# A change to a kernel

A Trainium2 kernel in Tile. Each change is traced through the code before it is run; then its result is given, and at the end why.

## The inputs

From the reference program:

~~~python
D_MODEL = 1024
BATCH = 1
SEQ = 2048
DEPTH = 2
HEAD_DIM = 64
N_HEADS = D_MODEL // HEAD_DIM
MEM_LEN = 256
MEM_HEADS = 4
SB_HEADS = (N_HEADS - MEM_HEADS) // 2
DIFF_HEADS = (N_HEADS - MEM_HEADS) // 2
DIFF_QK_DIM = HEAD_DIM // 2
DIFF_V_DIM = 2 * DIFF_QK_DIM
SWA_Q_HEADS = N_HEADS - MEM_HEADS
SWA_KV_HEADS = SWA_Q_HEADS // 4
SWA_GROUP = SWA_Q_HEADS // SWA_KV_HEADS
WINDOW = 128
BLOCK = 128
ROPE_THETA = 500000.0
ROPE_FRACTION = 4
MIX_WIDTH = N_HEADS * HEAD_DIM
DEEPNORM_ALPHA = (2 * DEPTH) ** 0.25
DEEPNORM_BETA = (8 * DEPTH) ** -0.25
LN_EPS = 1e-5
NEG_BIG = -1e30
N_EVEN = (DEPTH + 1) // 2
N_ODD = DEPTH // 2
EVEN_WIDTHS = (SB_HEADS * HEAD_DIM, SB_HEADS * HEAD_DIM, SB_HEADS * HEAD_DIM,
               DIFF_HEADS * 2 * DIFF_QK_DIM, DIFF_HEADS * 2 * DIFF_QK_DIM, DIFF_HEADS * DIFF_V_DIM,
               MEM_HEADS * HEAD_DIM, MIX_WIDTH)
EVEN_VALUE_SLOTS = (2, 5)
ODD_VALUE_SLOTS = (2,)
EVEN_IN = sum(EVEN_WIDTHS)
ODD_IN = sum(ODD_WIDTHS)
def setup_inputs(seed: int = 0) -> dict:
    key = jax.random.key(seed)
    ks = jax.random.split(key, 16)
    def nrm(k, shape, std):
        return std * jax.random.normal(k, shape, jnp.float32)
    fan = D_MODEL ** -0.5
    x = nrm(ks[0], (BATCH, SEQ, D_MODEL), 1.0)
    mem = nrm(ks[1], (BATCH, MEM_LEN, D_MODEL), 1.0)
    offsets = jax.random.randint(ks[2], (BATCH, 1), 0, 4096, dtype=jnp.int32)
    positions = offsets + jnp.arange(SEQ, dtype=jnp.int32)[None, :]
    memkv_scale = jnp.concatenate([jnp.ones((MEM_HEADS * HEAD_DIM,), jnp.float32),
                                   jnp.full((MEM_HEADS * HEAD_DIM,), DEEPNORM_BETA, jnp.float32)])
    out_std = MIX_WIDTH ** -0.5 * DEEPNORM_BETA
    return {
        'x': x,
        'mem': mem,
        'positions': positions,
        'w_in_even': nrm(ks[3], (N_EVEN, D_MODEL, EVEN_IN), fan) * _col_scale(EVEN_WIDTHS, EVEN_VALUE_SLOTS),
        'w_memkv_even': nrm(ks[4], (N_EVEN, D_MODEL, 2 * MEM_HEADS * HEAD_DIM), fan) * memkv_scale,
        'diff_lambda_even': nrm(ks[5], (N_EVEN, 4, DIFF_QK_DIM), 0.1),
        'diff_subln_even': 1.0 + nrm(ks[6], (N_EVEN, DIFF_V_DIM), 0.02),
        'w_out_even': nrm(ks[7], (N_EVEN, MIX_WIDTH, D_MODEL), out_std),
        'ln_g_even': 1.0 + nrm(ks[8], (N_EVEN, D_MODEL), 0.02),
        'ln_b_even': nrm(ks[9], (N_EVEN, D_MODEL), 0.02),
        'w_in_odd': nrm(ks[10], (N_ODD, D_MODEL, ODD_IN), fan) * _col_scale(ODD_WIDTHS, ODD_VALUE_SLOTS),
        'w_memkv_odd': nrm(ks[11], (N_ODD, D_MODEL, 2 * MEM_HEADS * HEAD_DIM), fan) * memkv_scale,
        'sinks_odd': nrm(ks[12], (N_ODD, SWA_Q_HEADS), 0.5),
        'w_out_odd': nrm(ks[13], (N_ODD, MIX_WIDTH, D_MODEL), out_std),
        'ln_g_odd': 1.0 + nrm(ks[14], (N_ODD, D_MODEL), 0.02),
        'ln_b_odd': nrm(ks[15], (N_ODD, D_MODEL), 0.02),
    }
def setup_inputs(seed=0):
    import zlib
    import numpy as np
    out = dict(_drawn_inputs(seed))
    spreads = {}
    factors = {'mem': 7.758,
     'w_memkv_even': 8.0,
     'diff_lambda_even': 8.0,
     'diff_subln_even': 8.0,
     'ln_g_even': 3.0,
     'ln_b_even': 2.848,
     'w_memkv_odd': 8.0,
     'sinks_odd': 64.0,
     'w_out_odd': 3.693,
     'ln_g_odd': 8.247,
     'ln_b_odd': 8.228}
    for name, (base, spread) in spreads.items():
        noise = np.random.default_rng([zlib.crc32(name.encode()), seed]).standard_normal(out[name].shape)
        drawn = base * np.exp(spread * noise) if base else spread * noise
        out[name] = jnp.asarray(drawn.astype(out[name].dtype))
    for name, factor in factors.items():
        out[name] = (out[name] * factor).astype(out[name].dtype)
    return out
~~~

## The kernel

This version passes the check below. Parts that the changes do not touch are left out, as marked.

~~~python
import math
from contextlib import ExitStack, contextmanager
import concourse.bass as bass
import concourse.tile as tile
from concourse import mybir
F32 = mybir.dt.float32
F32R = mybir.dt.float32r
BF16 = mybir.dt.bfloat16
I32 = mybir.dt.int32
AF = mybir.ActivationFunctionType
ALU = mybir.AluOpType
AX = mybir.AxisListType
S = 2048
D = 1024
P = 128
NB = S // P
TC = 512
NT = S // TC
NEG = -1e30
# ... lines 20 to 53 left out
class Net:
    def __init__(self, ctx, tc, ins, out):
# ... lines 56 to 59 left out
        self.sb = ctx.enter_context(tc.tile_pool(name="sb", bufs=1))
# ... lines 61 to 64 left out
    def nm(self, base):
        self.n += 1
        return f"{base}_{self.n}"
    @contextmanager
    def phase(self, bufs, banks, side="left"):
        with ExitStack() as ctx:
            layer = {k: (n, ctx.enter_context(self.tc.tile_pool(name=self.nm("p" + k), bufs=1, side=side, reuse_waits="tile")))
                     for k, n in bufs.items()}
            if banks:
                ps = ctx.enter_context(self.tc.tile_pool(name=self.nm("pp"), bufs=1, space=bass.MemoryType.PSUM, reuse_waits="tile"))
                layer.update({"ps" + k: (n, ps) for k, n in banks.items()})
            self.layers.append(layer)
            yield
            self.layers.remove(layer)
    def pool(self, tag):
        return next((layer[tag] for layer in reversed(self.layers) if tag in layer), None)
    def t(self, tag, dt=F32, shape=None):
        width = {"big": 2048, "wo": 1024, "row": 2176, "ex": 2048, "w": 1024, "rx": 1024, "gb": 1024, "kv": 2048}.get(tag, 512)
        n, pool = self.pool(tag)
        return pool.tile([P, width] if shape is None else shape, dt, tag=tag, bufs=n, name=self.nm(tag))
    def psum(self, tag, shape=None):
        n, pool = self.pool("ps" + tag)
        return pool.tile([P, 512] if shape is None else shape, F32, tag=tag, bufs=n, name=self.nm("ps" + tag))
    def tiny(self, w=8, dt=F32, tag="tiny", bufs=12):
        return self.sb.tile([P, w], dt, tag=tag, bufs=bufs, name=self.nm(tag))
# ... lines 90 to 93 left out
        k = self.turns.get(key, 0)
        self.turns[key] = k + 1
        return pattern[k % len(pattern)]
    def evac(self, out, in_, pattern="AV"):
        if self.turn(pattern, pattern) == "A":
            self.nc.scalar.copy(out, in_)
        else:
            self.nc.vector.tensor_copy(out, in_)
    def consts(self):
        nc, sb = self.nc, self.sb
        self.ident = sb.tile([P, P], F32, name="ident")
# ... lines 105 to 114 stand in the diff
        nc.vector.memset(self.halfpi, math.pi / 2)
        self.zero = sb.tile([P, 1], F32, name="zero")
        nc.vector.memset(self.zero, 0.0)
        self.mhalf = sb.tile([P, 8], F32, name="mhalf")
        nc.vector.memset(self.mhalf, -0.5)
        dl = self.t("c2")
        self.dma(dl[:, :128], self.i["dl"].partition_broadcast(P))
        pr = self.t("c2")[:, :64]
        dlv = dl[:, :128].rearrange("p (a b c) -> p a b c", a=2, b=2)
        nc.vector.tensor_mul(pr.rearrange("p (a c) -> p a c", a=2), dlv[:, :, 0, :], dlv[:, :, 1, :])
        sm = self.tiny(2)
# ... lines 126 to 128 left out
        self.nlam = sb.tile([P, 1], F32, name="nlam")
        nc.vector.tensor_sub(self.nlam, ex[:, 1:2], ex[:, 0:1])
        nc.vector.tensor_scalar_add(self.nlam, self.nlam, -LAMBDA_INIT)
        self.subg = sb.tile([P, 1], F32, name="subg")
# ... lines 133 to 136 left out
        self.nsink = sb.tile([P, 12], F32, name="nsink")
        self.dma(self.nsink, self.i["sinks"].partition_broadcast(P))
        nc.vector.tensor_scalar_mul(self.nsink, self.nsink, -1.0)
    def load_mask(self, k, place):
        t = self.t("c2")
        self.dma(t[:, :P], self.i["consts"][k])
        self.nc.vector.tensor_copy(self.mask[:, place * P:place * P + P], t[:, :P])
    def rope_tables(self, k, sink):
        nc = self.nc
        for t in range(NT):
            posi = self.t("c2", I32)
            self.dma(posi, self.i["pos"][t * TC:(t + 1) * TC].partition_broadcast(P))
            ang = self.t("c2")
            nc.vector.tensor_copy(ang, posi)
            nc.vector.tensor_scalar_mul(ang, ang, self.freq[:, k:k + 1])
            n = self.t("c2")
            nc.vector.tensor_scalar(n, ang, 1.0 / TWO_PI, MAGIC, ALU.mult, ALU.add)
            nc.vector.tensor_scalar_add(n, n, -MAGIC)
            for c in (C1, C2, C3):
                nc.vector.scalar_tensor_tensor(ang, n, -c, ang, ALU.mult, ALU.add)
# ... lines 157 to 164 left out
    def wtile_steps(self, src, n, eng):
        nc = self.nc
        raw = self.t("raw" if self.pool("raw") else "w", F32, [P, 1024])
        hi, lo = self.t("w", F32R), self.t("w", F32R)
        def fill(k):
            sl = slice(k * 1024 // n, (k + 1) * 1024 // n)
            self.dma(raw[:, sl], src[:, sl])
            nc.scalar.copy(hi[:, sl], raw[:, sl])
            eng.tensor_sub(lo[:, sl], raw[:, sl], hi[:, sl].bitcast(F32))
        return (tuple(x.rearrange("p (c f) -> p c f", c=8) for x in (hi, lo)), [lambda k=k: fill(k) for k in range(n)])
    def split(self, raw, tag):
        nc = self.nc
        hi, lo = self.t(tag, F32R), self.t(tag, F32R)
        nc.scalar.copy(hi, raw)
        nc.vector.tensor_sub(lo, raw, hi.bitcast(F32))
        return hi, lo
    def load_x(self, between):
        nc = self.nc
        self.xs = []
        for t in range(NT):
            row = []
            for h in range(2):
# ... lines 187 to 189 left out
                for c in range(0, 2048, n):
                    raw = self.t("w")[:, :n]
                    self.dma(raw, self.i["xT"][t, h, :, c:c + n])
                    nc.scalar.copy(hi[:, c:c + n], raw)
# ... lines 194 to 196 left out
                row.append((hi, lo))
            self.xs.append(row)
    def xpart(self, t, c, k, sl=slice(0, 512)):
        v = self.xs[t][c // 4][k].rearrange("p (c t) -> p c t", c=4)
        return v[:, c % 4, sl]
    def proj_t(self, w, t):
        return self.proj_side([w], t)[0]
    def proj_side(self, ws, t):
        out = [self.psum("mm") for _ in ws]
        for c in range(8):
            for ps, w in zip(out, ws):
                for k, (a, b) in enumerate(((0, 0), (0, 1), (1, 0))):
                    self.nc.tensor.matmul(ps, w[a][:, c, :], self.xpart(t, c, b), start=(c == k == 0), stop=(c == 7 and k == 2))
        return out
    def spill_parts(self, ps, dst, t, scale=None):
        nc = self.nc
        hi = self.t("c2", F32R)
        lo = self.t("c2", F32R)
        if scale is None:
            nc.scalar.copy(hi, ps)
            nc.vector.tensor_sub(lo, ps, hi.bitcast(F32))
        else:
            nc.scalar.mul(hi, ps, scale)
            nc.vector.scalar_tensor_tensor(lo, ps, scale, hi.bitcast(F32), ALU.mult, ALU.subtract)
        self.dma(dst[0, :, t * TC:(t + 1) * TC], hi)
        self.dma(dst[1, :, t * TC:(t + 1) * TC], lo)
    def rope(self, ps, cs, sn, shuf, t):
        nc = self.nc
        sl = slice(t * TC, (t + 1) * TC)
        q = self.t("c2")
        nc.scalar.copy(q, ps)
        sw = self.t("c2")
        nc.vector.stream_shuffle(sw, q, shuf)
        nc.gpsimd.tensor_mul(q, q, cs[:, sl])
        nc.vector.tensor_mul(sw, sw, sn[:, sl])
        nc.vector.tensor_add(q, q, sw)
        return q
    def layer1_proj(self):
# ... lines 235 to 268 left out
        for k, dst in enumerate((0, 1, self.sbq[1], self.sbk[1], self.sbq[2], self.sbk[2])):
            w = nxt
            for t in range(NT):
                ps = self.proj_t(w, t)
                if k < 2:
                    q = self.t("c2")
                    nc.scalar.mul(q, ps, 0.125)
                    for hh in range(2):
                        qs = self.t("c2", F32R)
# ... lines 278 to 294 left out
        for _ in side:
            pass
        self.nc = plain
        self.ropes = [[self.t("w") for _ in range(2)] for _ in range(2)]
# ... lines 299 to 302 left out
        for p in range(3):
            for base, dst in ((9, self.dfq), (12, self.dfk)):
                w = nxt
                for t in range(NT):
# ... lines 307 to 309 left out
                    hi = self.t("c2", F32R)
                    lo = self.t("c2", F32R)
                    nc.scalar.copy(hi, r)
# ... lines 313 to 317 left out
        for k, _ in enumerate(gates):
# ... lines 319 to 321 left out
    def rope_all(self):
        nc = self.nc
        def sink(dst):
            def store(t, ab, ang):
                nc.scalar.activation(ang, ang, AF.Sin)
                nc.scalar.activation(ab, ab, AF.Sin, bias=self.halfpi, scale=-1.0)
# ... lines 328 to 332 left out
    def vtile(self, g):
        wv = []
        for c in range(0, 8, 4):
            raw, hi, lo = self.t("w", F32, [P, 4, 256]), self.t("w", F32R, [P, 4, 256]), self.t("w", F32R, [P, 4, 256])
            self.dma(raw, self.i["wv"][g, :, c:c + 4, :])
            self.nc.scalar.copy(hi, raw)
            self.nc.gpsimd.tensor_sub(lo, raw, hi.bitcast(F32))
            wv.append((hi, lo))
        return wv
    def values(self, g, ws, side):
        nc = self.nc
        wv = ws[0]
        for b in range(NB):
            ps = self.psum("mm")
            k = 0
            for c in range(8):
                for x_, w_ in ((0, 0), (0, 1), (1, 0)):
                    lhs = self.xpart(b // 4, c, x_, slice((b % 4) * P, (b % 4 + 1) * P))
                    nc.tensor.matmul(ps[:, :256], lhs, wv[c // 4][w_][:, c % 4, :], start=(k == 0), stop=(k == 23))
                    k += 1
            v = self.t("c2")
# ... lines 354 to 359 left out
    def dup_parts(self, hi, lo, src, hh):
        nc = self.nc
        me, ot = slice(64 * hh, 64 * hh + 64), slice(64 - 64 * hh, 128 - 64 * hh)
        nc.scalar.copy(hi[me], src[me])
        nc.vector.tensor_sub(lo[me], src[me], hi[me].bitcast(F32))
        nc.scalar.copy(hi[ot], hi[me].bitcast(F32))
        nc.vector.tensor_copy(lo[ot], lo[me].bitcast(F32))
    def load_mem(self):
        mem = [self.t("w", F32, [P, 4, 256]) for _ in range(2)]
# ... lines 369 to 371 left out
    def memkv(self, W, mem, keep):
# ... lines 373 to 380 left out
        for f in range(4):
            yield
            w, nxt = nxt, load(f + 1) if f < 3 else None
            if f < 2:
                ps = self.psum("mm")
# ... lines 386 to 388 left out
                for hh in range(2):
                    h_ = m[:, hh] if keep else self.t("c2", F32R, [P, 2, 256])
# ... lines 391 to 393 left out
                mk.append(m)
            else:
                for b in range(2):
                    ps = self.psum("mm")
# ... lines 398 to 404 left out
    def tblocks(self, blocks, pattern="AV"):
        ps = self.psum("tp")
        n = len(blocks)
        for j, b in enumerate(blocks):
            self.nc.tensor.transpose(ps[:, j * P:(j + 1) * P], b, self.ident)
        o = self.t("wT" if self.pool("wT") else "c2")
        self.evac(o[:, :n * P], ps[:, :n * P], pattern)
        return o
    def softmax_pair(self, z, e, n0, sink=False):
        nc = self.nc
        nmx = self.tiny(2)
        nc.vector.reduce_max(nmx, z[:, :, n0:], axis=AX.X, negate=True)
        s = self.tiny(2)
        for hh in range(2):
            nc.scalar.activation(e[:, hh, n0:], z[:, hh, n0:], AF.Exp, bias=nmx[:, hh:hh + 1], accum_out=s[:, hh:hh + 1])
        r = self.tiny(2)
        nc.vector.reciprocal(r, s)
        if sink:
            nc.vector.memset(e[:, :, n0], 0.0)
        for hh in range(2):
            nc.vector.tensor_scalar_mul(e[:, hh, n0:], e[:, hh, n0:], r[:, hh:hh + 1])
    def mem_scores(self, qs, qcol, mk):
        z = self.psum("z", [P, 2, 256])
        for hh in range(2):
            for k in range(2):
                self.nc.tensor.matmul(z[:, hh, :], qs[:, hh, qcol], mk[:, hh, k, :], start=(k == 0), stop=(k == 1))
        e = self.t("e" if self.pool("e") else "c2", F32, [P, 2, 256])
# ... lines 432 to 435 left out
    def mem_values(self, wT, qcol, mv, pv):
        for b in range(2):
            for hh in range(2):
                self.nc.tensor.matmul(pv[64 * hh:64 * hh + 64, qcol], mv[:, b, 64 * hh:64 * hh + 64],
                                      wT[:, (2 * hh + b) * P:(2 * hh + b + 1) * P], start=(b == 0), stop=(b == 1))
    def mem_qb(self, qs, qcol, mk, mv, pv):
        self.mem_values(self.mem_turn(self.mem_scores(qs, qcol, mk)), qcol, mv, pv)
# ... lines 443 to 450 left out
    def load_sb(self, p):
        tag = "kd" if p == 1 else "kv"
        ks = [self.t(tag, F32R, [P, S]) for _ in range(2)]
        n = S if p else TC
        for lo in range(S - n, -1, -n):
# ... lines 456 to 461 left out
    def stick_breaking(self):
# ... lines 463 to 465 left out
        units = [(p, t, qi, c) for p, t in chunks for qi in range(3, -1, -1) for c in range(t, -1, -1)]
        kv, qs, sls, prs, zs, ws, wTs, pvs = {0: self.sb_first[:2]}, {(0, NT - 1): self.sb_first[2]}, {}, {}, {}, {}, {}, {}
        def begin(p, t):
# ... lines 469 to 474 left out
            if p == 2 and t == FT:
                self.fill = self.filler()
                steps.extend(next(self.fill))
                for f in steps[:4]:
                    f()
                del steps[:4]
# ... lines 481 to 484 left out
        def bounds(u):
            p, t, qi, c = u
            n = (4 * t + qi + 1) * P
            return n, c * 512, min(n, c * 512 + 512)
        def scores(u):
            p, t, qi, c = u
            n, lo, hi = bounds(u)
            m, diag, s0 = hi - lo, hi == n, int(lo == 0)
            if qi == 3 and c == t:
                begin(p, t)
            if c == t:
                prs[p, t, qi] = [self.t("row", F32, [P, 2048]) for _ in range(2)]
                for hh in range(2):
                    nc.gpsimd.memset(prs[p, t, qi][hh][:, n - 1:n], 1.0)
            z = self.psum("z", [P, 2, 512])
            for hh in range(2):
                for k in range(2):
# ... lines 502 to 508 stand in the diff
            n, lo, hi = bounds(u)
            m, s0, z = hi - lo, int(lo == 0), zs.pop(u)
            rest = self.t("s", F32, [P, 2, 512])
            self.nc.scalar.activation(rest[:, :, :m], z[:, :, :m], AF.Sigmoid, scale=-0.125)
            w = ws[u] = self.t("wb", F32, [P, 2, 512])
            self.nc.scalar.activation(w[:, :, :m], z[:, :, :m], AF.Sigmoid, scale=0.125)
            for hh in range(2):
                prr = prs[p, t, qi][hh]
                self.nc.vector.tensor_tensor_scan(
                    prr[:, lo + s0 - 1:hi - 1][:, ::-1], rest[:, hh, s0:m][:, ::-1], zero.to_broadcast([P, m - s0]),
                    prr[:, hi - 1:hi], ALU.mult, ALU.add)
# ... lines 520 to 524 left out
        def values(u):
            p, t, qi, c = u
            n, lo, hi = bounds(u)
            if qi == 3 and c == t:
                pvs[p, t] = self.psum("pv")
            pv, wT, nj = pvs[p, t], wTs.pop(u), (hi - lo) // P
            for j in range(nj):
                for hh in range(2):
                    self.nc.tensor.matmul(pv[64 * hh:64 * hh + 64, qi * P:(qi + 1) * P], kv[p][1][:, 4 * c + j, 64 * hh:64 * hh + 64],
                                          wT[hh][:, j * P:(j + 1) * P], start=(hi == n and j == 0), stop=(c == 0 and j == nj - 1))
            if qi == 0 and c == 0:
                mt = self.t("c2")
                self.nc.vector.tensor_mul(mt, pvs.pop((p, t)), sls.pop((p, t)))
                self.dma(self.m1[p, :, t * TC:(t + 1) * TC], mt, nc.scalar if p == 2 and t == 0 else None)
        done, steps = 0, []
        zero = self.psum("zero")[:, :1]
        nc.vector.memset(zero, 0.0)
# ... lines 542 to 544 left out
        for k, u in enumerate(units):
# ... lines 546 to 549 left out
                weights(units[k + SB_AHEAD])
            if u[0] == 2 and k > len(units) - 11:
                for f in steps[:1]:
                    f()
                del steps[:1]
            while k - done >= SB_GROUP or k == len(units) - 1 and done <= k:
                for v in units[done:done + SB_GROUP]:
                    values(v)
                done += SB_GROUP
        self.nc = nc
    def differential(self):
# ... lines 561 to 567 stand in the diff
        total = len(fill)
        beats = 0
        def mixed(a, b):
            order = sorted([((i + 0.5) / len(a), 0, i) for i in range(len(a))] + [((i + 0.5) / len(b), 1, i) for i in range(len(b))])
            return [(a, b)[k][i] for _, k, i in order]
        def take(steps, k):
            for f in steps[:k]:
                f()
            del steps[:k]
        for c in range(NT):
            self.load_dv(0, c)
        for s in range(-2, len(units)):
            scores, new = self.diff_scores(units[s + 2], rows) if s + 2 < len(units) else ([[]] * 4, [])
            mix = self.diff_mix(units[s + 1], rows) if 0 <= s + 1 < len(units) else [[]] * 4
            turns = self.diff_values(units[s], rows, tail) if 0 <= s else []
            for b in range(4):
                work = [f for c, (both, _) in enumerate(turns) if max(0, c - 1) == b for f in both]
# ... lines 585 to 593 stand in the diff
                work = mixed(work, fill[:n])
                del fill[:n]
                steps = mixed(scores[b], mix[b])
                if len(scores[b]) == 5 and mix[b]:
                    steps = scores[b][:2] + mix[b][:1] + scores[b][2:3] + mix[b][1:2] + scores[b][3:4] + mix[b][2:] + scores[b][4:]
                late = b == 0 and 0 < s + 2 < len(units) and units[s + 2][1:] == (0, 0)
                for f in (work + steps if late else mixed(steps, work)):
                    f()
                exps += new[2 * b:2 * b + 2]
                for groups in tail:
                    if groups:
                        for f in groups.pop(0):
                            f()
        take(pend, 9)
        take(fill, len(fill))
        self.nc = nc
        tail = [f for groups in tail for group in groups for f in group]
        return [None] * (14 - len(tail)) + tail
    def load_dk(self, p, c):
        k_ = self.t(("kc", "kc", "kc", "kd", "kd", "kd", "kc", "kc", "kd", "kc", "kd", "kc")[len(self.dk)], F32R, [P, 4, 512])
        for g in range(4):
            self.dma(k_[32 * g:32 * g + 32], self.dfk[p][g // 2, :, c * 512:c * 512 + 512].rearrange("(h r) t -> r h t", h=4))
        self.dk[p, c] = k_
    def load_dv(self, p, c):
        v = self.t("vc", F32, [P, 4, P])
        self.dma(v, self.v1[4 * c:4 * c + 4, :, 384 + p * P:384 + (p + 1) * P].rearrange("b k f -> k b f"))
        self.dv[p, c] = v
    def load_dq(self, p, k, h):
        for w in range(2):
            qs = self.t("qd" if h else "qa", F32R, [P, 4, 256])
            lo = (k if w else 3 - k) * TC + 256 * (h if w else 1 - h)
# ... lines 625 to 627 left out
    def diff_parts(self, unit):
        p, k, j = unit
        hi = 4 * (3 - k) + 3 - j
        return ((hi, 3 - k, 3 - j, (hi + 1) * P, 0), (4 * k + j, k, j, (4 * k + j + 1) * P, (hi + 1) * P))
    def diff_scores(self, unit, rows):
        p, k, j = unit
        scale = 32 ** -0.5
        parts = self.diff_parts(unit)
        def begin():
            if j == 0:
                self.dsum[p, k] = self.tiny(16, tag="s0", bufs=2)
            rows[unit] = [], self.tiny(4)
# ... lines 640 to 644 left out
        def chunk(hc, w, c):
            nc = self.nc
            qb, t, qi, n, col = parts[w]
            nch = (n + 511) // 512
            if c == 0 and w == 0:
                if hc == 0:
                    begin()
                rows[unit][0].append((self.t("row"), self.tiny(8, tag="mn", bufs=8)))
            e, mn = rows[unit][0][hc]
            mn = mn[:, 4 * w:4 * w + 4]
            lo, hi = c * 512, min(n, c * 512 + 512)
            m = hi - lo
            z = self.psum("z")
            diag = hi == n
# ... lines 659 to 670 stand in the diff
            if diag and w and hc == 3 and j == 3 and p < 2:
                for c in ((3, 2, 1) if k == 0 else (0,)):
                    self.load_dk(p + 1, c)
        def exps(hc, w):
            qb, t, qi, n, col = parts[w]
            e, mn = rows[unit][0][hc]
            s0, s1 = self.dsum[p, k], rows[unit][1]
            a = 8 * w + 2 * qi + hc // 2
            acc = s1[:, hc // 2 * 2 + w:hc // 2 * 2 + w + 1] if hc % 2 else s0[:, a:a + 1]
            self.nc.scalar.activation(e[:, col:col + n], e[:, col:col + n], AF.Exp, bias=mn[:, 4 * w + (w and n > 512):4 * w + (w and n > 512) + 1], scale=-1.0, accum_out=acc)
        order = [(w, c) for w in range(2) for c in range((parts[w][3] + 511) // 512)]
        return ([[lambda hc=hc, w=w, c=c: chunk(hc, w, c) for w, c in order] for hc in range(4)],
                [lambda hc=hc, w=w: exps(hc, w) for hc in range(4) for w in range(2)])
    def diff_mix(self, unit, rows):
        p, k, j = unit
        parts = self.diff_parts(unit)
        cf = {}
        def inverse(hh):
            cf[hh] = self.tiny(2)
            self.nc.vector.reciprocal(cf[hh], rows[unit][1][:, 2 * hh:2 * hh + 2])
        def factor(hh):
            i0, i1 = 2 * parts[0][2] + hh, 8 + 2 * parts[1][2] + hh
            self.nc.vector.scalar_tensor_tensor(cf[hh], self.dsum[p, k][:, i0:i1 + 1:i1 - i0], self.nlam, cf[hh], ALU.mult, ALU.mult)
        def mix(hh):
            x, y = rows[unit][0][2 * hh][0], rows[unit][0][2 * hh + 1][0]
            n = parts[0][3]
            for w, (lo, hi) in ((1, (n, 17 * P)), (0, (0, n // 2)), (0, (n // 2, n))):
                def piece(lo=lo, hi=hi, w=w):
                    self.nc.vector.scalar_tensor_tensor(x[:, lo:hi], y[:, lo:hi], cf[hh][:, w:w + 1], x[:, lo:hi], ALU.mult, ALU.add)
                late[hh].append(piece)
            late[hh].pop(0)()
        def take(hh, k):
            for f in late[hh][:k]:
                f()
            del late[hh][:k]
        late = [], []
        i0, f0, m0 = lambda: inverse(0), lambda: factor(0), lambda: mix(0)
        i1, f1, m1 = lambda: inverse(1), lambda: factor(1), lambda: mix(1)
        return [[i0, f0, m0, lambda: take(0, 1)], [lambda: take(0, 1), i1, f1, m1], [lambda: take(1, 1)], [lambda: take(1, 1)]]
    def diff_values(self, unit, rows, tail):
        p, k, j = unit
        parts = self.diff_parts(unit)
        def turn(w, c, hh, wT):
            qb, t, qi, n, col = parts[w]
            if j == 0 and c == 0 and hh == 0:
                self.dsl[p, t] = self.load_silu(self.silu[3 + p], t)
            lo, hi = col + c * 512, col + min(n, c * 512 + 512)
            wT.append(self.tblocks([rows[unit][0][2 * hh][0][:, b:b + P] for b in range(lo, hi, P)], EVAC_C))
# ... lines 719 to 733 stand in the diff
        out = []
        for w in (1, 0):
            for c in range((parts[w][3] + 511) // 512):
                wT = []
# ... lines 738 to 746 stand in the diff
            for j in range(4):
                self.nc.tensor.transpose(x["tp"][:, j * P:(j + 1) * P], uT[:, j * P:(j + 1) * P], self.ident)
        def copy():
            x["u"] = self.t("c2")
            self.nc.scalar.copy(x["u"], x.pop("tp"))
        def square():
            x["sq"] = self.t("c2")
            self.nc.scalar.activation(x["sq"], x["u"], AF.Square)
        def sums():
            v, t0 = self.tiny(8), self.tiny(8)
            self.nc.vector.reduce_sum(v, x["sq"].rearrange("p (h d) -> p h d", d=64), axis=AX.X)
            self.nc.vector.scalar_tensor_tensor(t0, s0, EPS, s0, ALU.mult, ALU.mult)
            self.nc.vector.scalar_tensor_tensor(v, v, 1.0 / 64, t0, ALU.mult, ALU.add)
            x["v"] = v
        def power():
            self.nc.gpsimd.tensor_tensor(x["v"], x["v"], self.mhalf, ALU.pow)
            u = x["u"].rearrange("p (h d) -> p h d", d=64)
            self.nc.gpsimd.tensor_mul(u, u, x["v"].unsqueeze(2).to_broadcast([P, 8, 64]))
        def back():
            x["tp"] = self.psum("tp")
            for j in range(4):
                self.nc.tensor.transpose(x["tp"][:, j * P:(j + 1) * P], x["u"][:, j * P:(j + 1) * P], self.ident)
        def scale():
            mt = self.t("c2")
            self.nc.vector.scalar_tensor_tensor(mt, x.pop("tp"), self.subg, self.dsl[p, t], ALU.mult, ALU.mult)
            self.dma(self.m1[3 + p, :, t * TC:(t + 1) * TC], mt)
        steps = turn, copy, square, sums, power, back, scale
        tail.append([[steps[k] for k in group] for group in GROUPS])
    def filler(self):
        i = self.i
        tiles = (0, 1, 2, 6, 7)
        wo, raws, parts, res = {}, {}, {}, {}
# ... lines 779 to 782 left out
        def wsplit(h, k):
            w = wo[h, k] = self.t("wo", F32R, [P, 2, 512])
            self.nc.scalar.copy(w[:, 0, :], raws[k])
            (self.nc.vector if h else self.nc.gpsimd).tensor_sub(w[:, 1, :], raws[k], w[:, 0, :].bitcast(F32))
        def load(f):
            if f < len(blocks):
# ... lines 789 to 792 left out
                parts[f] = m
# ... lines 794 to 797 left out
        def split(f):
            if f < len(blocks):
                m = parts[f]
                mh, ml = self.t("mp", F32R, [P, 5, P]), self.t("mp", F32R, [P, 5, P])
                self.nc.scalar.copy(mh, m)
                self.nc.gpsimd.tensor_sub(ml, m, mh.bitcast(F32))
                parts[f] = mh, ml
        def products(f, c):
            if c == 0:
                res["ps"] = self.psum("mm")
            for k, (a, b) in enumerate(((0, 0), (0, 1), (1, 0))):
                self.nc.tensor.matmul(res["ps"], parts[f][a][:, c, :], wo[blocks[f][0], c][:, b, :], start=(c == 0 and k == 0), stop=(c == 4 and k == 2))
        def finish(f):
            h, tb = blocks[f]
            self.nc.vector.scalar_tensor_tensor(res[f], res[f], ALPHA, res["ps"], ALU.mult, ALU.add)
# ... lines 813 to 826 left out
    def memory(self, mk, mv):
# ... lines 828 to 833 left out
        e, wT, pv = {}, {}, {}
        cols = [slice(qi * P, (qi + 1) * P) for qi in range(4)]
        for u in range(34):
            if u > 1:
                k, qi = (u - 2) // 4, (u - 2) % 4
                f, t = chunks[k]
                if qi == 0:
                    pv[k] = self.psum("pv")
                self.mem_values(wT[u - 2], cols[qi], mv[:, :, f * P:(f + 1) * P], pv[k])
                if qi == 3:
                    o = self.t("c2")
                    self.evac(o, pv[k])
                    self.dma(self.om[f, :, t * TC:(t + 1) * TC], o)
            if 0 < u < 33:
                wT[u - 1] = self.mem_turn(e[u - 1])
            if u < 32:
                k, qi = u // 4, u % 4
                if qi == 1 and k < 7:
                    load(k + 1)
                e[u] = self.mem_scores(got[k], cols[qi], mk[chunks[k][0]])
            yield
    def load_wo(self, wsrc, tiles, raws, pattern, copy):
        w = []
        for c in tiles:
# ... lines 858 to 860 left out
            copy(wt[:, 0, :], raw)
            eng = self.nc.gpsimd if self.turn("wo", pattern) == "P" else self.nc.vector
            eng.tensor_sub(wt[:, 1, :], raw, wt[:, 0, :].bitcast(F32))
            w.append(wt)
        return w
    def out_mm(self, mp, w, hs):
        ps = self.psum("mm")
# ... lines 868 to 873 left out
    def out_proj(self, w, msrc, spans, res, alpha, lng, lnb, tbs, ahead):
# ... lines 875 to 891 left out
        for k, tb in enumerate(tbs):
# ... lines 893 to 896 left out
            self.nc.scalar.copy(mh, m)
            nc.gpsimd.tensor_sub(ml, m, mh.bitcast(F32))
            st = self.tiny(12, tag="st", bufs=2)
            for h in range(2):
# ... lines 901 to 904 left out
                else:
                    nc.vector.scalar_tensor_tensor(r[:, hs], r[:, hs], alpha, ps, ALU.mult, ALU.add)
# ... lines 907 to 912 left out
            nc.vector.scalar_tensor_tensor(r, r, mvr[:, 0:1], g, ALU.subtract, ALU.mult)
            if alpha:
                for hs in (slice(0, 512), slice(512, 1024)):
                    nc.vector.scalar_tensor_tensor(r[:, hs], r[:, hs], rs, b[:, hs], ALU.mult, ALU.add)
# ... lines 917 to 921 left out
    def join(self, tail):
# ... lines 923 to 932 left out
        def turn(tb, r):
            self.dma(self.x2[tb], r)
            t, q = tb // 4, tb % 4
            sl = slice(q * P, (q + 1) * P)
            for h in range(2):
                ps = self.psum("tp")
# ... lines 939 to 941 left out
                if t == last:
                    if h not in raws:
                        raws[h] = self.t("ex")
                    nc.scalar.copy(raws[h].rearrange("p (c t) -> p c t", c=4)[:, :, sl], view[0])
                else:
                    if (t, h) not in xs:
                        xs[t, h] = self.t("big", F32R), self.t("big", F32R)
                    hi, lo = (x.rearrange("p (c t) -> p c t", c=4)[:, :, sl] for x in xs[t, h])
                    nc.scalar.copy(hi, view[0])
# ... lines 951 to 954 left out
        for k in range(NB):
            ready.append(next(blocks))
            for f in plan.get(k, ()):
                if tail[f]:
                    tail[f]()
# ... lines 960 to 975 left out
        for _ in gates:
            pass
        self.nc = nc
    def qstack_head(self, qs, src, hh, eng):
        me, ot = slice(64 * hh, 64 * hh + 64), slice(64 - 64 * hh, 128 - 64 * hh)
        self.nc.scalar.copy(qs[me], src[me])
# ... lines 982 to 984 left out
        for hh in range(2):
            self.qstack_head(qs[:, hh, :], src, hh, eng)
        return qs
    def rope2_chunk(self, ps, cs, scale, n=P, eng=None):
        nc = self.nc
        eng = eng or nc.gpsimd
        q = self.t("c2")
        nc.scalar.mul(q[:n], ps[:n], scale)
        sw = self.t("c2")
# ... lines 994 to 998 left out
    def load_silu(self, src, t):
        sl = self.t("sl")
        self.dma(sl, src[:, t * TC:(t + 1) * TC])
        return sl
    def swa_scores(self, qb, head, qs, qcol, ks):
        nc = self.nc
        n0 = P if qb == 0 else 0
        ns = P - 1 if qb == 0 else 0
        z = self.psum("z", [P, 2, 256])
        lo = n0 + qb % 4 * P
        for hh in range(2):
            for k in range(2):
                nc.tensor.matmul(z[:, hh, n0:], qs[:, hh, qcol], ks[:, k, lo:lo + 256 - n0], start=(k == 0), stop=(k == 1))
# ... lines 1012 to 1018 stand in the diff
            nc.scalar.activation(e[:, hh, ns:], e[:, hh, ns:], AF.Exp, bias=nmx[:, hh:hh + 1], scale=-1.0, accum_out=s[:, hh:hh + 1])
        nc.vector.reciprocal(r, s)
        nc.vector.memset(e[:, :, ns], 0.0)
        for hh in range(2):
            if hh:
                nc.scalar.mul(e[:, hh, ns:], e[:, hh, ns:], r[:, hh:hh + 1])
            else:
                nc.vector.tensor_scalar_mul(e[:, hh, ns:], e[:, hh, ns:], r[:, hh:hh + 1])
        return e
    def swa_turn(self, qb, e):
        return self.tblocks([e[:, hh, b * P:(b + 1) * P] for hh in range(2) for b in range(qb == 0, 2)], "AAV")
    def swa_values(self, qb, wT, qcol, vg, pv):
        nb = 2 - (qb == 0)
        for i in range(nb):
            blk = qb - nb + 1 + i
            for hh in range(2):
                j = hh * nb + i
                self.nc.tensor.matmul(pv[64 * hh:64 * hh + 64, qcol], vg[blk // 4][:, blk % 4, :], wT[:, j * P:(j + 1) * P],
                                      start=(i == 0), stop=(i == nb - 1))
    def gates(self, W, dst, om=None, m1=None, order=None, ws=None):
# ... lines 1039 to 1042 left out
        def load(k):
            if om is not None and k < len(order) and order[k][0] >= 6:
                f, t = order[k]
                done[f, t] = self.t("c2")
                self.dma(done[f, t], om[f - 6, :, t * TC:(t + 1) * TC])
        for k, (f, t) in enumerate(order):
            if f not in ws:
                ws[f] = self.wtile(W[f])
            sl = slice(t * TC, (t + 1) * TC)
            load(k + AHEAD)
            ps = self.proj_t(ws[f], t)
            sg = self.t("c2")
            nc.scalar.activation(sg, ps, AF.Sigmoid)
            nc.vector.tensor_mul(sg, ps, sg)
            if (f, t) in done:
                nc.vector.tensor_mul(sg, sg, done.pop((f, t)))
                self.dma(m1[f, :, sl], sg)
            else:
                self.dma(dst[f][:, sl], sg)
            yield
    def layer2_kv(self):
# ... lines 1064 to 1067 left out
        def values(g, t, vt):
            tp = self.psum("tp")
            for j in range(4):
                self.nc.tensor.transpose(tp[:, j * 64:(j + 1) * 64], vt[:64, j * P:(j + 1) * P], self.ident[:64, :64])
            v = self.t("c2")
            nc.vector.tensor_copy(v[:, :256], tp[:, :256])
# ... lines 1074 to 1076 left out
        for t in range(NT):
            sl = slice(t * TC, (t + 1) * TC)
            cs = self.t("cs", F32, [P, 2, 512])
            self.dma(cs[:64], self.rope2[:, :64, sl].rearrange("k p t -> p k t"))
            for g in range(3):
                ps = self.proj_t(ws[g], t)
                vt = self.t("c2")
                nc.vector.tensor_copy(vt[:64], ps[64:])
                r = self.rope2_chunk(ps, cs, 1.0, 64)
                hi = self.t("c2", F32R)
                nc.scalar.copy(hi[:64], r[:64])
                nc.vector.tensor_sub(r[:64].bitcast(F32R), r[:64], hi[:64].bitcast(F32))
                self.dma(self.k2[g][:, 0, sl], hi[:64])
                self.dma(self.k2[g][:, 1, sl], r[:64])
# ... lines 1091 to 1095 left out
    def layer2(self):
# ... lines 1097 to 1105 left out
        def queries(i):
            f, t = order[i]
            got = {}
            def part(n):
                if n == 0:
                    got["ps"] = self.psum("mm")
                w = weights(f)
                for c in (2 * n, 2 * n + 1):
                    for k, (a, b) in enumerate(((0, 0), (0, 1), (1, 0))):
                        self.nc.tensor.matmul(got["ps"], w[a][:, c, :], self.xpart(t, c, b), start=(c == 0 and k == 0),
                                              stop=(c == 7 and k == 2))
                if n == 3:
# ... lines 1118 to 1120 left out
                    else:
                        q = self.t("c2")
# ... lines 1123 to 1128 left out
                    if i == 29:
                        raws = [x[:, 1024 * h:1024 * h + 1024] for x in (self.t("big"), self.t("big")) for h in range(2)]
                        out.extend(self.load_wo(self.i["wouto"], range(8), raws * 2, "P", nc.scalar.copy))
            return [lambda n=n: part(n) for n in range(4)]
        def gate(i):
            t = order[i][1]
            got = {}
            def part(n):
                if n == 0:
                    got["ps"] = self.psum("mm")
                for c in (2 * n, 2 * n + 1):
                    for k, (a, b) in enumerate(((0, 0), (0, 1), (1, 0))):
                        self.nc.tensor.matmul(got["ps"], wts[8][a][:, c, :], self.xpart(t, c, b), start=(c == 0 and k == 0),
                                              stop=(c == 7 and k == 2))
                if n == 3:
                    sls[i] = self.t("sl")
# ... lines 1145 to 1173 left out
        cols = [slice(qi * P, (qi + 1) * P) for qi in range(4)]
        fill = [(4 * (i - 1) + n - 5, f) for i in range(2, 32) for n, f in enumerate(queries(i))]
        fill += [(122 + n, f) for n, f in enumerate(gate(30) + gate(31))]
# ... lines 1177 to 1182 left out
        for u in range(128 + 5):
            if u < 128:
                i, qi = u // 4, u % 4
                f, t = order[i]
                if f < 6:
                    es[u] = self.swa_scores(4 * t + qi, 2 * f, qss[i], cols[qi], ks[f, t])
                else:
                    es[u] = self.mem_scores(qss[i], cols[qi], ks[f])
# ... lines 1191 to 1196 left out
            if u >= 5:
                i, qi = (u - 5) // 4, (u - 5) % 4
                f, t = order[i]
                if qi == 0:
                    pvs[i] = self.psum("pv")
                if f < 6:
                    v = {t_: vs.get((f, t_)) for t_ in (t - 1, t)}
                    self.swa_values(4 * t + qi, wTs.pop(u - 5), cols[qi], v, pvs[i])
                else:
                    self.mem_values(wTs.pop(u - 5), cols[qi], vs[f], pvs[i])
                if qi == 3:
                    mt = sls.pop(i)
                    nc.vector.tensor_mul(mt, pvs.pop(i), mt)
                    self.dma(self.m2[f, :, t * TC:(t + 1) * TC], mt, nc.scalar if i > 29 else None)
            if 3 <= u < 128 + 3:
                f, t = order[(u - 3) // 4]
                wTs[u - 3] = self.swa_turn(4 * t + (u - 3) % 4, es.pop(u - 3)) if f < 6 else self.mem_turn(es.pop(u - 3))
            if u % 4 == 3 and u < 124:
                load_v(u // 4 + 1)
        self.nc = nc
# ... lines 1217 to 1223 stand in the diff
                with self.phase({"big": 8, "w": 13, "c2": 9, "mv": 2}, {"mm": 3, "z": 2, "tp": 2, "pv": 1}):
                    self.layer1_proj()
                right = ExitStack()
                right.enter_context(self.phase({"rx": 3, "mp": 5, "wo": 5, "kc": 3, "qa": 2}, {}, "right"))
                with self.phase({"row": 4, "wb": 4, "s": 3, "wT": 7}, {"z": 2, "tp": 2, "pv": 1, "zero": 1}, "right"):
                    self.stick_breaking()
            self.rp = dr.tile([NB, P, D], F32, name="rp")
# ... lines 1231 to 1237 stand in the diff
            with self.phase({"big": 16}, {}):
                with self.phase({"w": 4, "raw": 1}, {"mm": 5, "tp": 3}):
                    with self.phase({"ex": 1, "m": 2, "mp": 4, "rx": 5, "gb": 2}, {}):
                        self.join(tail)
                    with self.phase({"w": 6, "cs": 2, "c2": 7}, {}):
                        self.layer2_kv()
                        for _ in self.gates(i["wo"][11:19], self.silu2, order=[(f, t) for f in range(2, 7) for t in range(NT)] + [(7, 3), (7, 0)]):
# ... lines 1245 to 1251 stand in the diff
                    self.nc = PinnedCore(nc, self.tc, ("tensor",))
                    for tb, r in self.out_proj(w, self.m2, ((0, 8),), self.x2, ALPHA, i["ln_go"], i["ln_bo"], tbs, 3):
                        n = D // 2 if tb == tbs[-1] else D
                        for c in range(0, D, n):
                            self.dma(self.out[tb][:, c:c + n], r[:, c:c + n], nc.scalar if c else None)
def build(tc, ins, out):
    with ExitStack() as ctx:
        net = Net(ctx, tc, ins, out)
        net.run()
    return net
def layout(inputs):
# ... lines 1263 to 1272 left out
    consts = np.stack([np.eye(P), np.where(k > q, 0.0, NEG), np.where(k <= q, 0.0, NEG)]).astype(np.float32)
    freq = np.zeros((P, 2), np.float32)
    for col, per, half in ((0, 32, 4), (1, 64, 8)):
        f = np.exp(-(np.arange(half, dtype=np.float32) / np.float32(half)) * np.float32(math.log(500000.0)))
        for r in range(P):
            if r % per < 2 * half:
                freq[r, col] = -f[r % per] if r % per < half else f[r % per - half]
# ... lines 1280 to 1314 left out
~~~

## The check

Each version is built for the chip and then run in the instruction-level simulator with its race detector on. The run must end, and the outputs must be finite and agree with the reference within bounds. A version can fail by a data race, a semaphore race, a deadlock, NaN or inf, wrong values, a read of memory that it has not written, or a refusal by the build. The simulator fills memory that was never written with NaN and refuses most reads of bytes that still belong to an earlier tile. Tile gives a tile its slot at its first write; tiles of one tag take their slots in the order in which the code first writes them, while other ready work may be reordered; a deadlock over slots is found when the kernel is built. The race detector takes semaphore waits and drains, with what follows from them, as order. Queue order serves between TensorE's matmuls and transposes, except in the row-tile case below; on another engine it does not order a compute instruction's write after an earlier compute instruction's read, whatever the distance. It also counts as data races, when nothing orders them, two engines on one PSUM bank and 32-partition quadrant, reads included; two matmuls from different row tiles of one tiling mode into one bank and quadrant; and two Pool instructions in which different Q7 cores both read or both write the same 16 partitions, the cores being counted from each operand's start partition. A wait on an engine's compute instruction covers its earlier compute instructions. Most reads of SBUF or PSUM bytes last written under another tensor's name are refused, padding included.

## Change 1, to the kernel above

~~~diff
--- before.py
+++ after.py
@@ -105,10 +105,10 @@
         self.dma(self.ident, self.i["consts"][0])
         self.identb = sb.tile([P, P], BF16, name="identb")
         nc.vector.tensor_copy(self.identb, self.ident)
-        self.mask = sb.tile([P, 3 * P + 2], BF16, name="mask")
-        nc.vector.memset(self.mask[:, :2 * P], 0.0)
-        nc.vector.memset(self.mask[:, 3 * P:], NEG)
-        self.load_mask(2, 2)
+        self.mask = sb.tile([P, 4 * P + 2], BF16, name="mask")
+        nc.vector.memset(self.mask[:, :3 * P], 0.0)
+        nc.vector.memset(self.mask[:, 4 * P:], NEG)
+        self.load_mask(2, 3)
         self.freq = sb.tile([P, 2], F32, name="freq")
         self.dma(self.freq, self.i["freq"])
         self.halfpi = sb.tile([P, 1], F32, name="halfpi")
@@ -502,7 +502,7 @@
                     self.nc.tensor.matmul(z[:, hh, :m], qs[p, t][:, hh, k, qi * P:(qi + 1) * P], kv[p][0][hh][:, lo:hi], start=(k == 0),
                                           stop=(k == 1 and not diag))
                 if diag:
-                    self.nc.tensor.matmul(z[:, hh, m - P:m], self.identb, self.mask[:, 2 * P + 1:3 * P + 1], start=False, stop=True)
+                    self.nc.tensor.matmul(z[:, hh, m - P:m], self.identb, self.mask[:, 3 * P + 1:4 * P + 1], start=False, stop=True)
             zs[u] = z
         def weights(u):
             p, t, qi, c = u
@@ -561,7 +561,7 @@
         nc = self.nc
         self.nc = PinnedCore(nc, self.tc, ("tensor", "scalar"))
         units = [(p, k, j) for p in range(3) for k in range(2) for j in range(4)]
-        self.dv, self.dsl, self.dsum, self.dpv = {}, {}, {}, {}
+        self.dv, self.dsl, self.dsum, self.dpv, self.duT = {}, {}, {}, {}, {}
         rows = {}
         exps, pend, tail = [], [], []
         fill = [f for steps in self.fill for f in steps]
@@ -585,9 +585,10 @@
                 if turns:
                     pend += [f for c in PRODUCTS[b] for f in turns[c][1]]
                 if pend:
-                    work.append(lambda fs=pend: take(fs, len(fs)))
+                    work.insert(len(work) if b else 0, lambda fs=pend: take(fs, len(fs)))
                 pend = turns[4][1] if turns and b == 3 else []
-                work[2:2] = exps[:2]
+                at = 2 if b else 3
+                work[at:at] = exps[:2]
                 del exps[:2]
                 beats += HEAD if s < 0 else 1
                 n = max(0, int(total * beats / (4 * (len(units) + 2 * HEAD) * FILL)) - total + len(fill))
@@ -659,12 +660,11 @@
             q = self.dq[p, k, j // 2, w][:, hc, (qi % 2) * P:(qi % 2 + 1) * P]
             nc.tensor.matmul(z[:, :m], q, self.dk[p, c][:, hc, :m], start=True, stop=True)
             before = mn[:, :1] if w and c else 3e38
-            acc, n0 = mn[:, c:c + 1], max(0, m - 3 * P) if diag else m
-            if n0:
-                nc.vector.tensor_scalar(e[:, col + lo:col + lo + n0], z[:, :n0], -scale, before, ALU.mult, ALU.min, accum_out=acc)
+            acc = mn[:, c:c + 1]
             if diag:
-                nc.vector.tensor_tensor_reduce(e[:, col + lo + n0:col + hi], z[:, n0:m], self.mask[:, 3 * P + n0 - m:3 * P], -scale,
-                                               acc if n0 else before, ALU.add, ALU.min, acc)
+                nc.vector.tensor_tensor_reduce(e[:, col + lo:col + hi], z[:, :m], self.mask[:, 4 * P - m:4 * P], -scale, before, ALU.add, ALU.min, acc)
+            else:
+                nc.vector.tensor_scalar(e[:, col + lo:col + hi], z, -scale, before, ALU.mult, ALU.min, accum_out=acc)
             if w and c == 0:
                 first, k_ = rows[unit][0][hc][1], (parts[0][3] + 511) // 512
                 nc.vector.tensor_reduce(first[:, :1], first[:, :k_], AX.X, ALU.min)
@@ -719,15 +719,23 @@
         def product(w, c, half, wT):
             qb, t, qi, n, col = parts[w]
             nch = (n + 511) // 512
-            if j == 0 and c == 0 and half == 0:
-                self.dpv[p, t] = self.psum("pv")
-            pv = self.dpv[p, t]
+            if w == 1 and c == 0 and half == 0:
+                self.dpv[unit] = self.psum("pv", [P, 2, P])
+            pv = self.dpv[unit][:, w, :]
             for i in range(2 * half, min(2 * half + 2, qb + 1 - 4 * c)):
                 for hh in range(2):
-                    self.nc.tensor.matmul(pv[64 * hh:64 * hh + 64, qi * P:(qi + 1) * P], self.dv[p, c][:, i, 64 * hh:64 * hh + 64],
+                    self.nc.tensor.matmul(pv[64 * hh:64 * hh + 64, :], self.dv[p, c][:, i, 64 * hh:64 * hh + 64],
                                           wT[hh][:, i * P:(i + 1) * P], start=(c == 0 and i == 0), stop=(4 * c + i == qb))
+            if c == nch - 1 and half:
+                if j == 0:
+                    self.duT[p, t] = self.t("uT")
+                if w == 0:
+                    for w_, (_, t_, qi_, _, _) in enumerate(parts):
+                        self.nc.scalar.copy(self.duT[p, t_][:, qi_ * P:(qi_ + 1) * P], self.dpv[unit][:, w_, :])
+                    if j == 3:
+                        for w_ in (1, 0):
+                            self.diff_norm(p, parts[w_][1], self.dsum[p, k][:, 8 * w_:8 * w_ + 8], self.duT[p, parts[w_][1]], tail)
             if j == 3 and c == nch - 1 and half:
-                self.diff_norm(p, t, self.dsum[p, k][:, 8 * w:8 * w + 8], pv, tail)
                 if w == 0 and p < 2:
                     for c in ((3,) if k == 0 else (0, 1, 2)):
                         self.load_dv(p + 1, c)
@@ -738,9 +746,7 @@
                 out.append(([lambda w=w, c=c, hh=hh, wT=wT: turn(w, c, hh, wT) for hh in range(2)],
                             [lambda w=w, c=c, half=half, wT=wT: product(w, c, half, wT) for half in range(2)]))
         return out
-    def diff_norm(self, p, t, s0, pv, tail):
-        uT = self.t("c2")
-        self.nc.scalar.copy(uT, pv)
+    def diff_norm(self, p, t, s0, uT, tail):
         x = {}
         def turn():
             x["tp"] = self.psum("tp")
@@ -1012,7 +1018,7 @@
         e = self.t("e", F32, [P, 2, 256])
         nmx, s, r = self.tiny(2), self.tiny(2), self.tiny(2)
         for hh in range(2):
-            nc.vector.tensor_tensor_reduce(e[:, hh, n0:], z[:, hh, n0:], self.mask[:, P + n0:3 * P], -1.0, self.nsink[:, head + hh:head + hh + 1],
+            nc.vector.tensor_tensor_reduce(e[:, hh, n0:], z[:, hh, n0:], self.mask[:, 2 * P + n0:4 * P], -1.0, self.nsink[:, head + hh:head + hh + 1],
                                            ALU.add, ALU.min, nmx[:, hh:hh + 1])
         nc.vector.tensor_copy(e[:, :, ns], self.nsink[:, head:head + 2])
         for hh in range(2):
@@ -1217,7 +1223,7 @@
         return out
     def run(self):
         nc, dr, i = self.nc, self.dr, self.i
-        with self.phase({"c2": 3, "sl": 2}, {}):
+        with self.phase({"c2": 3, "sl": 2, "uT": 3}, {}):
             keys = ExitStack()
             keys.enter_context(self.phase({"kd": 3}, {}))
             with self.phase({"kv": 3, "qs": 2}, {}):
@@ -1231,7 +1237,7 @@
             self.silu2 = [dr.tile([P, S], F32, name=f"silu2_{f}") for f in range(8)]
             self.m2 = dr.tile([8, P, S], F32, name="m2")
             with self.phase({"qd": 2, "wT": 7, "vc": 4, "row": 9},
-                            {"mm": 1, "z": 3, "tp": 2, "pv": 2}):
+                            {"mm": 1, "z": 4, "tp": 2, "pv": 1}):
                 tail = self.differential()
             keys.close()
             right.close()
@@ -1245,7 +1251,7 @@
                             pass
                 with self.phase({"w": 4, "raw": 1, "cs": 2, "e": 4, "wT": 4, "kc": 2, "qs": 2, "vg": 4},
                                 {"mm": 2, "z": 3, "tp": 2, "pv": 1}):
-                    self.load_mask(1, 1)
+                    self.load_mask(1, 2)
                     w = self.layer2()
                 with self.phase({"gb": 2, "m": 3, "mp": 5, "rx": 6}, {"mm": 8}):
                     tbs = [4 * t + q for t in (3, 0, 1, 2) for q in range(3, -1, -1)]
~~~

### Trace

1. Hunks, in order.
 - `consts`: `mask` grows from 3P+2 to 4P+2 BF16 columns. The zeros cover 0:3P, NEG sits from 4P, and constant 2 goes to place 3.
 - `scores`: the diagonal operand becomes `mask[:, 3P+1:4P+1]`.
 - `differential`: adds dict `duT`. The pending products go to the front of `work` at b = 0, and the exps go in at index 3 there.
 - `chunk`: a diagonal chunk is one `tensor_tensor_reduce` over all m columns with `mask[:, 4P-m:4P]`.
 - `product`: one PSUM tile `pv` [P, 2, P] per unit. ScalarE copies it into SBUF tiles of the new tag `uT`, and both norms start at the end of w = 0.
 - `diff_norm`: takes the SBUF `uT`; its own `c2` tile and copy go.
 - `swa_scores`: mask slice 2P+n0:4P.
 - `run`: the outermost phase gains `"uT": 3`. The differential's banks become z 4, tp 2, pv 1, mm 1. `load_mask(1, 2)` replaces place 1.

2. Mask. `load_mask` writes `place * P:place * P + P`, so place 3 fills 384:512 and column 512 is NEG. The `scores` slice 385:513 is the old slice moved by P. For m = 512 the differential slice is 0:512, three zero blocks and the causal block; for m = 128 it is 384:512. Before layer 2, `load_mask(1, 2)` fills 256:384. `swa_scores` then reads 256:512 for n0 = 0, or 384:512 for qb = 0. Every byte read was written under the name `mask`, so these slices agree.

3. Score minima. Is the seed still right? With w = 1, qb = 4k+j is at most 7, so there are at most two chunks and c = 1 is always diagonal. The `tensor_scalar` branch therefore always has `before` = 3e38. A non-diagonal chunk has m = 512, so the unsliced `z` matches the 512-column output. With w = 1 and c = 1 the reduction is seeded by `mn[:, :1]` and writes column 1 of that half, full column 5, which `exps` selects when n > 512. The new instruction has one PSUM input (`z`) and one SBUF tensor (`mask`), legal for VectorE under the Trainium skill's PSUM page. This closes.

4. PSUM. Banks: 1 + 4 + 2 + 1 = 8. The `pv` tile is 256 fp32 columns, 1 KiB, inside one bank. w = 1 and w = 0 share bank and quadrants, so the start matmul of w = 0 clears the bits of w = 1. The skill's PSUM page says that only bits are cleared, not data, so a finished w = 1 sum survives. Turns are built `for w in (1, 0)`; the products' order depends on `PRODUCTS`, whose lines are left out. The two copies read after the last w = 0 product, and the next unit's tile waits for them in the one slot.

5. Work order at b = 0. `work.insert(len(work) if b else 0, ...)` runs the pending products before turns 0 and 1. The carried `turns[4][1]` already has its `wT`. If `PRODUCTS[0]` named turn 0, its `wT` list would still be empty; that constant is left out, so nothing is concluded. The exps at index 3 stay within the same beat. hc 3 is still exponentiated at the next b = 0, before `mix` of hh = 1 at b = 1.

6. Norms. Both are now appended to `tail` at once. Flattened at the end they give at most 14 steps, which is what `14 - len(tail)` allows. Their `c2` pressure depends on `GROUPS`, left out. `duT` for a chunk is first written at j = 0 and its four column blocks are written by j = 3, before the transposes read them.

7. Space. The phase `{"c2": 3, "sl": 2, "uT": 3}` is outermost, so its pool is live under every inner phase, `stick_breaking` included. `t("uT")` has the default width 512 in F32, 2,048 bytes a slot, so three slots add 6,144 bytes. Is there room? The phases open during `stick_breaking`, in bytes per partition:
 - Outer: `c2` 3 × 2,048 = 6,144; `sl` 2 × 2,048 = 4,096.
 - `kd` 3 × 8,192 = 24,576. `kv` 3 × 8,192 = 24,576 (`[P, S]` F32R).
 - `qs` is indexed `[:, hh, k, qi * P:(qi + 1) * P]`, 2 × 2 × 512 elements. At four bytes that is 8,192, and two make 16,384.
 - Left subtotal: 75,776.
 - Right: `mp` 5 × 2,560 = 12,800 (`[P, 5, P]`); `wo` 5 × 4,096 = 20,480; `kc` 3 × 8,192 = 24,576 (`[P, 4, 512]`); `qa` 2 × 4,096 = 8,192; subtotal 66,048.
 - `rx` is allocated in lines left out. `finish` combines `res[f]` with the 512-column `res["ps"]`, which suggests at least 2,048 bytes a slot: 6,144.
 - Inner: `row` 4 × 8,192 = 32,768; `wb` 4 × 4,096 = 16,384; `s` 3 × 4,096 = 12,288; `wT` 7 × 2,048 = 14,336; subtotal 75,776.

8. Total. Before: 75,776 + 66,048 + 6,144 + 75,776 = 223,744. The `sb` pool comes on top: `ident` 512, `identb` 256, `mask` 772, twelve `tiny` slots 384, `mn` 256, `s0` 128, and smaller constants, over 2,300 bytes. That is about 226,100. The Trainium skill's SBUF page gives 224 KiB active per partition, 229,376 bytes, with a usable figure near 208 KiB after the descriptor scratch. The passing code already lies above 208 KiB (212,992), so that figure is not binding in this build; the physical 229,376 is an upper bound. It also rules out 4 KiB `rx` slots, since 223,744 + 6,144 = 229,888 would already have exceeded it. The old slack is about 3,200 bytes.

9. After: 223,744 + 6,144 = 229,888 for the phases alone, 512 bytes over 229,376 before any constant. With `sb`, whose mask grew by 256, it is about 232,500, some 3,100 over. Does a first write only in `differential` help? The `uT` pool sits below `kd`, `kv` and `qs` on the left side and stays open across both phases, so its slots belong to the partition's layout during `stick_breaking` too. The removed `uT = self.t("c2")` gives nothing back, since `c2` keeps three slots.

10. Cross-check with the differential phase: 16,384 outer, 24,576 `kd`, 72,192 right, and `qd` 8,192, `wT` 14,336, `vc` 8,192, `row` 9 × 8,704 = 78,336. That is 222,208, plus `sb` about 224,800, which fits. The tight phase is the earlier one, which never uses `uT`.

11. Weighing. The mask, the minima and the bank count close on printed lines. `PRODUCTS` and `GROUPS` leave order and `c2` pressure open, with no fault shown. The space sum is the one place where printed sizes go past the memory; its unprinted parts are the shape of `rx`, the element size of `qs` and the exact allocator limit. Such an overflow would be met at build time, before any execution. The forecast is a refusal for lack of SBUF space.

Verdict before the run: the build refuses it (chance of passing: 21 in 100).

### Result

The version was refused by the build.

~~~text
ValueError: Not enough space for pool "pwT_846" with 14 kb per partition, max_allocated=0 in MemoryType.SB. There was 8.4375 kb per partition left
  Pool allocated at kernel.py:71
  line 1318, in kernel: build(tc, args, out)
  line 1264, in build: with ExitStack() as ctx:
~~~

## Trying a fix

Steps 7 to 9 found it: `"uT": 3` adds 6 KiB under `stick_breaking`, whose last pool, `pwT_846`, needs 14 KiB and finds 8.4375. The shortfall is 5.5625 KiB; removing one `uT` slot and one `s` slot frees 2 + 4 KiB.

~~~diff
--- before.py
+++ after.py
@@ -1224,5 +1224,5 @@
     def run(self):
         nc, dr, i = self.nc, self.dr, self.i
-        with self.phase({"c2": 3, "sl": 2, "uT": 3}, {}):
+        with self.phase({"c2": 3, "sl": 2, "uT": 2}, {}):
             keys = ExitStack()
             keys.enter_context(self.phase({"kd": 3}, {}))
@@ -1232,5 +1232,5 @@
                 right = ExitStack()
                 right.enter_context(self.phase({"rx": 3, "mp": 5, "wo": 5, "kc": 3, "qa": 2}, {}, "right"))
-                with self.phase({"row": 4, "wb": 4, "s": 3, "wT": 7}, {"z": 2, "tp": 2, "pv": 1, "zero": 1}, "right"):
+                with self.phase({"row": 4, "wb": 4, "s": 2, "wT": 7}, {"z": 2, "tp": 2, "pv": 1, "zero": 1}, "right"):
                     self.stick_breaking()
             self.rp = dr.tile([NB, P, D], F32, name="rp")
~~~

The pool should find 14.4375 KiB for its 14. Two `uT` slots hold one pair, whose transposes likely precede the next pair's copies, and `rest` serves only its own scans in the printed lines. Later phases still carry 4 KiB of `uT`; `differential` has room by step 10, `join` is partly unprinted. The larger risk is a hidden deadlock over three `c2` slots with both norms in step, as `GROUPS` is left out. A pass is somewhat likelier than not. Chance of passing: 57 in 100.

The patched version passed the check.

The patched version passed, so the freed 6 KB made room and the feared `c2` deadlock did not appear; it was not run on a chip. The patch cures the fault. It gives up one `uT` slot and one `s` slot, which leaves `rest` two slots. Neither cut was run alone, but 2 KB or 4 KB by itself falls short of 5.5625. That `uT` and `s` could spare a slot rested partly on left-out lines.

## Why change 1 failed

Pools that are open together must fit together, whichever of them a phase uses; the rule comes from the message and the code. Before the change `uT` did not exist, and its absence left `"wT": 7` in `stick_breaking` its room. The wider `mask` adds 256 bytes to the 6 KB, so the earlier slack was 0.6875 KB, if nothing is padded.

On a chip. The build refuses this version, so no program exists and nothing reaches a chip.

The trace in hindsight. The forecast was right. Step 7 decided it, with steps 8 and 9: `uT` is charged while `stick_breaking` is open. Two figures are false.

Step 8, "The old slack is about 3,200 bytes": the message gives 8.4375 + 6 + 0.25 − 14 = 0.6875 KB, 704 bytes if unpadded. Step 9, "some 3,100 over": the shortfall is 5.5625 KB, 5,696 bytes.

Steps 7 and 8 rested on guesses: the `rx` slot size (the printed `t` defaults that tag to 1024 columns), the element size of `qs`, and 229,376 bytes as the limit. The doubts about `PRODUCTS` and `GROUPS` in steps 5 and 6 did not come true: the patched version keeps those lines of the change and passed. No second fault showed.

To carry over. When a change adds a tag, or slots of one, to an outer phase, charge the new slots to every phase opened inside it, including those that never use the tag, and add up the tightest one.
